# A change to a kernel

A Trainium2 kernel in raw Bass. Each change is traced through the code before it is run; then its result is given, and at the end why.

## The inputs

From the reference program:

~~~python
D_MODEL = 2048
BATCH = 1
SEQ = 256
DEPTH = 1
DEC_BATCH = 8
DEC_SEQ = 4
PAST_LEN = 1024
PAGE_SIZE = 128
HEAD_DIM = 128
N_MIX_HEADS = D_MODEL // HEAD_DIM
MEM_HEADS = 4
FOX_HEADS = (N_MIX_HEADS - MEM_HEADS) // 2
HGRN_HEADS = N_MIX_HEADS - MEM_HEADS - FOX_HEADS
FOX_W = FOX_HEADS * HEAD_DIM
HGRN_W = HGRN_HEADS * HEAD_DIM
MEM_W = MEM_HEADS * HEAD_DIM
MIX_W = FOX_W + HGRN_W + MEM_W
IN_W = 3 * FOX_W + FOX_HEADS + 4 * HGRN_W + MEM_W
MEM_TOKENS = 256
Q_BLOCK = 128
HGRN_CHUNK = 64
N_GROUPS = 4
EXPERTS_PER_GROUP = 8
N_EXPERTS = N_GROUPS * EXPERTS_PER_GROUP
EXPERT_FF = D_MODEL // 4
TOP_K = 2
MOE_BLOCK = 128
EPS = 1e-6
FOX_FORGET_BIAS = 2.0
kernel_name = 'hymba_fox_hgrn2_hier_moe_step'
~~~

The reference program's inputs, by name, type and shape:

~~~text
x_prompt: float32 [1, 256, 2048]
x_sample: float32 [8, 4, 2048]
cache_fox_k: float32 [1, 80, 128, 6, 128]
cache_fox_v: float32 [1, 80, 128, 6, 128]
cache_fox_logf: float32 [1, 80, 128, 6]
cache_mem_k: float32 [1, 8, 256, 4, 128]
cache_mem_v: float32 [1, 8, 256, 4, 128]
state_hgrn: float32 [1, 8, 6, 128, 128]
page_table: int32 [8, 8]
mem_prompt: float32 [1, 256, 2048]
g_attn_norm: float32 [1, 2048]
w_in: float32 [1, 2048, 5894]
b_fox_f: float32 [1, 6]
g_fox_q: float32 [1, 128]
g_fox_k: float32 [1, 128]
lb_logits: float32 [2, 768]
g_hgrn_out: float32 [1, 128]
g_mem_norm: float32 [1, 2048]
w_mem_kv: float32 [1, 2048, 1024]
g_mem_q: float32 [1, 128]
g_mem_k: float32 [1, 128]
w_out: float32 [1, 2048, 2048]
g_ffn_norm: float32 [1, 2048]
w_router_group: float32 [1, 2048, 4]
b_router_group: float32 [1, 4]
w_router_expert: float32 [1, 2048, 32]
b_router_expert: float32 [1, 32]
w_gate_e: float32 [1, 32, 2048, 512]
w_up_e: float32 [1, 32, 2048, 512]
w_down_e: float32 [1, 32, 512, 2048]
~~~

## The kernel

This version passes the check below. Parts that the changes do not touch are left out, as marked.

~~~python
from contextlib import ExitStack
import concourse.bass as bass
from concourse import mybir
D = 2048
P = 128
KC = D // P
SEQ = 256
NB, NL = 8, 4
NS = NB * NL
T = SEQ + NS
TILES = [(0, P), (P, P), (SEQ, NS)]
MEM = 256
HF, HG, HM = 6, 6, 4
# ... lines 14 to 16 left out
NPG, PG = 8, 128
# ... lines 18 to 26 left out
SCALE = float(P) ** -0.5
# ... lines 28 to 39 left out
def build(nc, x_prompt, x_sample, cache_fox_k, cache_fox_v, cache_fox_logf, cache_mem_k, cache_mem_v,
# ... lines 41 to 46 left out
    ALU, ACT, AX = mybir.AluOpType, mybir.ActivationFunctionType, mybir.AxisListType
# ... lines 48 to 51 left out
    w_kv_d = w_mem_kv[0].rearrange("(k p) n -> p k n", p=P)
# ... lines 53 to 65 left out
    with ctx:
# ... lines 67 to 71 left out
        ident = sb("ident", [P, P])
# ... lines 73 to 83 left out
        cols = sb("cols", [P, 65])
        eps_t = sb("eps_t", [P, 1])
        one_t = sb("one_t", [P, 1])
        lbw = sb("lbw", [P, 6, HG])
        gq = sb("gq", [P, 5])
        ssq = sb("ssq", [P, 8])
        rstd = sb("rstd", [P, 8])
        b_f = sb("b_f", [HF, 1])
        G_ATT, G_MEM, G_FFN = cols[:, 0:KC], cols[:, KC:2 * KC], cols[:, 2 * KC:3 * KC]
        g_fq, g_fk, g_hn, g_mq, g_mk = (cols[:, 48 + n:49 + n] for n in range(5))
        lb0, lb1 = cols[:, 53:59], cols[:, 59:65]
# ... lines 95 to 107 left out
        CAT = RAW + NBLK * T
        MRAW = CAT + KC * T
        MTOK = MRAW + 8 * MEM
        TOK = MTOK + 2 * 1024
        WORK = TOK + 9 * FW
# ... lines 113 to 115 left out
        junk = view(CAT, D)
        junk_dve = view(CAT + D, D)
# ... lines 118 to 120 left out
        memT = view(TOK, KC, MEM)
        ktok, vtok = (view(TOK + n * 3 * FW, 3, FW) for n in range(2))
        xT = view(WORK, KC, T)
        wslot = [view(WORK + KC * T + n * KC * 384, KC, 384) for n in range(2)]
# ... lines 125 to 204 left out
        g_ffn_r = sb("g_ffn_r", [P, KC])
# ... lines 206 to 262 left out
        lfpages = view(MTOK, PG * HF)[0:NB * NPG]
# ... lines 264 to 272 left out
        PS = ctx.enter_context(nc.psum_tensor("PS", [P, 8, 512], f32))
        consts_set = sem("consts_set")
        rows_in = sem("rows_in")
        cols_filled = sem("cols_filled")
        cols_set = sem("cols_set")
        gains_set = sem("gains_set")
        tok_in = [sem(f"tok_in{n}") for n in range(5)]
        ssq_clear = sem("ssq_clear")
        ssq_done = sem("ssq_done")
        sqrt_done = sem("sqrt_done")
        scaled = sem("scaled")
        tT_filled = sem("tT_filled")
        tT_drained = sem("tT_drained")
        w_in_slot = [sem(f"w_in_slot{n}") for n in range(2)]
        wff_in = sem("wff_in")
        blk_filled = sem("blk_filled")
        blk_drained = sem("blk_drained")
# ... lines 290 to 304 left out
        lfpages_in = sem("lfpages_in")
        lfp_filled = sem("lfp_filled")
        lfp_drained = sem("lfp_drained")
# ... lines 308 to 362 left out
        lb_diff = sem("lb_diff")
# ... lines 364 to 397 left out
        k_in = tok_in + [sem(f"k_in{n}") for n in range(5, NPG)]
# ... lines 399 to 401 left out
        kt_act = sem("kt_act")
        kt_dve = sem("kt_dve")
        q_clear = sem("q_clear")
        q_set = sem("q_set")
        d_scored = sem("d_scored")
# ... lines 407 to 412 stand in the diff
        d_oc = sem("d_oc")
        d_ot = sem("d_ot")
        d_t = sem("d_t")
        d_tc = sem("d_tc")
        d_pv = sem("d_pv")
        d_out = sem("d_out")
        dve_step = sem("dve_step")
        NORM = [(mem_tok_in[:, 0], P, 3), (mem_tok_in[:, 1], P, 4),
                (x_tok[:, 0], P, 0), (x_tok[:, 1], P, 1), (x_tok[:, 2], NS, 2)]
# ... lines 422 to 428 stand in the diff
        NORMS += [(cat[:, 6 + h, :], T, 4) for h in range(HG)]
        NB0 = len(NORMS)
        NORMS += [(raw[:, MQ + h, :], T, 2) for h in range(HM)]
        assert NN == len(NORMS) and NA == 16
        SUMS = [range(4 * q, 4 * q + 4) for q in range(4)] + [range(NA, NA + 4), range(NA + 4, NA + 6), range(NB0, NN)]
# ... lines 434 to 437 left out
        def by_token_fills(dst, b0):
            return [(dst[0:n, t, h0 * P:(h0 + m) * P], n, [raw[:, b0 + h, t0:t0 + n] for h in range(h0, h0 + m)])
                    for t, (t0, n) in enumerate(TILES) for h0, m in ((0, 4), (4, 2))]
# ... lines 441 to 458 left out
        def width(u):
            fox, h, qb = UNITS[u]
            return (qb + 1) * P if fox else MEM
# ... lines 462 to 471 left out
        def _(sp):
            for n, d in ((0, mem_tok_d[0]), (1, mem_tok_d[1])):
                sp.dma_start(NORM[n][0], d).then_inc(tok_in[n], 16)
            sp.dma_start(rows[0:16, :], g_attn_norm[0].rearrange("(k p) -> k p", p=P)).then_inc(rows_in, 16)
            sp.dma_start(rows[16:32, :], g_mem_norm[0].rearrange("(k p) -> k p", p=P)).then_inc(rows_in, 16)
            sp.dma_start(rows[32:48, :], g_ffn_norm[0].rearrange("(k p) -> k p", p=P)).then_inc(rows_in, 16)
# ... lines 478 to 488 stand in the diff
            sp.dma_start(wslot[0][:, :, 0:256], w_kv_d[:, :, 768:1024]).then_inc(w_in_slot[0], 16)
            hg0 = FF_COL + HF
            with sp.Fori(0, 3) as g:
                sp.wait_ge(blk_filled, g * 6 + 6)
                sp.dma_start(wslot[1][:, :, 0:2 * P], w_in_d[:, :, ds(g * 2 * P + hg0, 2 * P)]).then_inc(w_in_slot[1], 16)
                sp.dma_start(wslot[1][:, :, 2 * P:3 * P], w_in_d[:, :, ds(g * 2 * P + (hg0 + FW), P)]).then_inc(w_in_slot[1], 16)
                sp.wait_ge(blk_filled, g * 6 + 8)
                sp.dma_start(wslot[0][:, :, 0:P], w_in_d[:, :, ds(g * 2 * P + (hg0 + FW + P), P)]).then_inc(w_in_slot[0], 16)
                sp.dma_start(wslot[0][:, :, P:3 * P], w_in_d[:, :, ds(g * 2 * P + (hg0 + 2 * FW), 2 * P)]).then_inc(w_in_slot[0], 16)
            for half in (1, 0):
                sp.wait_ge(blk_filled, 26 - 2 * half)
                for k in (0, KC // 2):
                    sp.dma_start(wslot[half][:, k:k + KC // 2, :], w_in_d[:, k:k + KC // 2, 384 * (1 - half):384 * (2 - half)]).then_inc(w_in_slot[half], 16)
            for i in range(2):
                for half in (1, 0):
                    sp.wait_ge(blk_filled, 6 * i + 32 - 3 * half)
                    col = (i + 1) * FW + 384 * (1 - half)
                    sp.dma_start(wslot[half], w_in_d[:, :, col:col + 384]).then_inc(w_in_slot[half], 16)
            mq0, gt0 = IN_W - MW, IN_W - MW - FW
            sp.wait_ge(blk_filled, 41)
            sp.dma_start(wslot[1], w_in_d[:, :, mq0:mq0 + 384]).then_inc(w_in_slot[1], 16)
            sp.wait_ge(blk_filled, 44)
            sp.dma_start(wslot[0][:, :, 0:P], w_in_d[:, :, mq0 + 384:mq0 + 512]).then_inc(w_in_slot[0], 16)
            sp.dma_start(wslot[0][:, :, P:3 * P], w_in_d[:, :, gt0:gt0 + 2 * P]).then_inc(w_in_slot[0], 16)
            sp.wait_ge(blk_filled, 47)
            sp.dma_start(wslot[1], w_in_d[:, :, gt0 + 2 * P:gt0 + 5 * P]).then_inc(w_in_slot[1], 16)
            no = 0
            sp.wait_ge(tk_drained, NTF)
            for dst_p, dst_s, src in ((fox_k_p, fox_k_s, ktok), (fox_v_p, fox_v_s, vtok)):
                sp.dma_start(dst_p[0, 0].rearrange("(a t) h d -> t a (h d)", t=P), src[:, 0:2, :]).then_inc(out_done, 16)
                sp.dma_start(dst_s[0].rearrange("b l h d -> (b l) (h d)"), src[0:NS, 2, :]).then_inc(out_done, 16)
# ... lines 520 to 529 left out
            def load_key_page(b, g, first=False):
# ... lines 531 to 533 left out
                sp.dma_start(kpage[g], k_pages[ds(page, 1)].rearrange("g t n -> t (g n)")).then_inc(k_in[g], 16)
# ... lines 535 to 539 left out
            sp.dma_start(wslot[0][:, :, 0:P], w_in_d[:, :, gt0 + 5 * P:gt0 + 6 * P]).then_inc(w_in_slot[0], 16)
# ... lines 541 to 559 left out
            for t, (t0, n) in enumerate(TILES):
# ... lines 561 to 568 left out
            def load_unit(p, g, x):
                src = (w_gate_r, w_up_r, w_down_r)[g // 2]
                sp.dma_start(group_unit(g, x).rearrange("p (k n) -> p k n", n=src.shape[4]),
                             src[ds(p * XQ + x, 1), g % 2].rearrange("e p k n -> p (e k) n")).then_inc(group_in[g % 3], 16)
            def load_last_unit(x):
                sp.dma_start(group_unit(GROUPS - 1, x)[:, 0:D], w_down_q[(QUADS - 1) * XQ + x, 2]).then_inc(group_in[2], 16)
            def load_last_columns():
                for c in range(4):
                    cols = slice(c * 512, (c + 1) * 512)
                    for x in range(XQ):
                        sp.dma_start(group_unit(GROUPS - 1, x)[:, D + c * 512:D + (c + 1) * 512],
                                     w_down_q[(QUADS - 1) * XQ + x, 3, :, cols]).then_inc(last_in[c], 16)
# ... lines 581 to 617 left out
            def expert_loads(e, first=False):
                for c in range(2):
                    cols = slice(c * 256, (c + 1) * 256)
                    if not first:
                        sp.wait_ge(mg_filled, e * 4 + (2 * c - 2))
                    for q in range(2):
                        sp.dma_start(wg_u[c][:, 8 * q:8 * q + 8, :],
                                     w_gate_r[ds(e, 1), q, :, :, cols].rearrange("e p k n -> p (e k) n")).then_inc(unit_in[2 * c], 16)
                    if not first:
                        sp.wait_ge(mu_filled, e * 4 + (2 * c - 2))
                    for q in range(2):
                        sp.dma_start(wu_u[c][:, 8 * q:8 * q + 8, :],
                                     w_up_r[ds(e, 1), q, :, :, cols].rearrange("e p k n -> p (e k) n")).then_inc(unit_in[2 * c + 1], 16)
                for c in range(2):
                    cols = slice(c * 1024, (c + 1) * 1024)
                    if not first:
                        sp.wait_ge(md_filled, e * NPART + (6 * c - 5))
                    sp.dma_start(wd_u[c], w_down_d[ds(e, 1), :, :, cols].rearrange("e p k n -> p (e k) n")).then_inc(unit_in[4 + c], 16)
# ... lines 636 to 649 left out
        def _(pool):
            n_set = 0
            def fill(ap, v):
                nonlocal n_set
                pool.memset(ap, v).then_inc(consts_set, 1)
                n_set += 1
            def pick(ap, op, value, base, pattern, cm):
                nonlocal n_set
                pool.wait_ge(consts_set, n_set)
                pool.affine_select(out=ap, in_=ap, compare_op=op, fill=value, base=base, pattern=pattern,
                                   channel_multiplier=cm).then_inc(consts_set, 1)
                n_set += 1
            fill(ident[:, :], 0.0)
            fill(ones[:, :], 1.0)
            pick(ident[:, :], ALU.not_equal, 1.0, 0, [[-1, P]], 1)
            fill(eps_t[:, :], EPS)
            fill(one_t[:, :], 1.0)
# ... lines 667 to 690 left out
            assert n_set == N_CONSTS, n_set
            pool.dma_start(ptab[:, :], page_table.rearrange("b (g a) -> (b g) a", a=1)).then_inc(ptab_in, 16)
            pool.wait_ge(ptab_in, 16)
            pool.indirect_dma_start(out=lfpages, out_offset=None, in_=logf_d,
                                    in_offset=bass.IndirectOffsetOnAxis(ap=ptab[:, 0:1], axis=0)).then_inc(lfpages_in, 16)
            pool.wait_ge(lfp_filled, 1)
# ... lines 697 to 740 left out
                    load_values(i * 2 + (u + 2), u)
            pool.wait_ge(d_pv, NB - 1)
            load_mem_values(NB - 1)
            pool.wait_ge(wo_drained, KC)
            pool.memset(h_scaled[:, 2, :], 0.0).then_inc(consts_set, 1)
# ... lines 746 to 767 stand in the diff
                act.wait_ge(blk_filled, j + 1)
                act.activation(mraw[:, j, :], PS[:, j, 0:MEM], ACT.Copy).then_inc(blk_drained, 1)
            for n, j in enumerate(ORDER):
                act.wait_ge(blk_filled, 8 + n + 1)
                act.activation(raw[:, 6 * (n // 2) + n % 2, :], PS[:, j, 0:T], ACT.Copy).then_inc(blk_drained, 1)
            def group_prep(g, hq, hf, hi):
                act.wait_ge(blk_drained, g * 6 + 14)
# ... lines 775 to 777 left out
                act.activation(gW[0], hf, ACT.Sigmoid, scale=-1.0)
                act.activation(gV, hi, ACT.Copy).then_inc(hg_prep, 1)
            with act.Fori(0, 2) as g:
                group_prep(g, raw[:, ds(g * 2 + HQ, 2), :], raw[:, ds(g * 2 + HFG, 2), :], raw[:, ds(g * 2 + HI, 2), :])
                for n, j in enumerate(ORDER):
                    act.wait_ge(blk_filled, g * 6 + (14 + n + 1))
                    act.activation(raw[:, ds(g * 2 + (6 * (n // 2) + n % 2 + 2), 1), :], PS[:, j:j + 1, 0:T], ACT.Copy).then_inc(blk_drained, 1)
            group_prep(2, raw[:, HQ + 4:HQ + 6, :], raw[:, HFG + 4:HFG + 6, :], raw[:, HI + 4:HI + 6, :])
            for n, j in enumerate(ORDER):
                act.wait_ge(blk_filled, 26 + n + 1)
                act.activation(raw[:, FQ + n, :], PS[:, j, 0:T], ACT.Copy).then_inc(blk_drained, 1)
            def block_out(n):
                act.wait_ge(blk_filled, LAST0 + n + 1)
                act.activation(raw[:, LAST[n], :], PS[:, n % 2, 0:T], ACT.Copy).then_inc(blk_drained, 1)
            def square(n):
                src, w, g = NORMS[n]
                act.activation(sq_of[SLOT[n]][:, 0:w], src, ACT.Square).then_inc(hn_sq, 1)
            act.wait_ge(parity_set, 1)
            act.wait_ge(hg_done, 4)
            for f in range(6):
                t, c, m = f // 2, (f % 2) * 4, 4 - 2 * (f % 2)
                act.wait_ge(vt_filled, f + 1)
                src = PS[:, 6 + f % 2, 0:m * P]
                if t < 2:
                    act.activation(vpar[:, 0, t, c * P:(c + m) * P], src, ACT.Copy, scale=parity[:, 0:1])
                    act.activation(vpar[:, 1, t, c * P:(c + m) * P], src, ACT.Copy, scale=parity[:, 1:2]).then_inc(vt_drained, 1)
                else:
                    act.activation(vsam[:, c * P:(c + m) * P], src[0:NS], ACT.Copy).then_inc(vt_drained, 1)
            block_out(0)
            for h in range(HG):
# ... lines 808 to 810 left out
                act.activation(ktil[:, 0:2, :], PS[:, 2, 0:2 * P].rearrange("p (a k) -> p a k", a=2), ACT.Copy)
                act.activation(ktil[0:NS, 2, :], PS[0:NS, 2, 2 * P:3 * P], ACT.Copy).then_inc(kt2_drained, 1)
                if h < 4:
                    act.wait_ge(blk_drained, LAST0 + 1)
# ... lines 815 to 818 left out
                else:
                    act.wait_ge(blk_drained, LAST0 + 2)
# ... lines 821 to 824 left out
            def tokens_out(n):
                dst, m, srcs = TOKF[n]
                act.wait_ge(tk_filled, n + 1)
                act.activation(dst, PS[0:m, TOKB[n], 0:len(srcs) * P], ACT.Copy).then_inc(tk_drained, 1)
            def roots(q):
# ... lines 830 to 832 left out
                act.activation(hn_r[:, :], PS[:, 6, 0:T], ACT.Sqrt, bias=eps_t[:, :], scale=1.0 / P).then_inc(hn_sqrt, 1)
            def unit_step(s):
                if s < NU:
# ... lines 836 to 838 left out
                    act.activation(probs[:, s % 2, 0:width(s)], PS[:, 2 + s % 2, 0:width(s)], ACT.Exp, bias=nmax[:, s % 2:s % 2 + 1],
                                   accum_out=psum_p[:, s % 2:s % 2 + 1]).then_inc(pa_exp, 1)
                if s >= 2:
                    fox, h, qb = UNITS[s - 2]
                    act.wait_ge(pa_pv, s - 1)
                    act.activation(cat[:, h if fox else 12 + h, qb * P:(qb + 1) * P], PS[:, 5, 0:P], ACT.Copy).then_inc(pa_out, 1)
            act.wait_ge(ff_filled, 1)
            act.wait_ge(wff_in, 48)
            act.activation(ff_strips, PS[:, 2, 0:T], ACT.Copy).then_inc(ff_drained, 1)
# ... lines 848 to 851 left out
            act.wait_ge(blk_drained, LAST0 + 6)
# ... lines 853 to 855 left out
            act.activation(ffz[:, :], PS[0:HF, 3, 0:T], ACT.Identity, bias=b_f[:, :]).then_inc(ff_drained, 1)
# ... lines 857 to 860 left out
            act.activation(ffw[:, :], ffw[:, :], ACT.Exp, scale=-1.0).then_inc(lf_act, 1)
            act.wait_ge(lf_act, 2)
            act.activation(ffw[:, :], ffw[:, :], ACT.Ln, bias=one_t[0:HF, :]).then_inc(lf_act, 1)
# ... lines 864 to 866 left out
            act.activation(negc[:, :], PS[0:HF, 7, 0:SEQ], ACT.Copy, scale=-1.0).then_inc(negc_set, 1)
# ... lines 868 to 877 left out
            act.activation(after_page[:, :], PS[0:NB * HF, 4, NS:NS + NPG], ACT.Copy).then_inc(decay_set, 1)
            act.wait_ge(decay_set, 1)
            for g in range(NPG):
                act.activation(decay[:, g * PG:(g + 1) * PG], PS[0:NB * HF, 2 + g // 4, (g % 4) * P:(g % 4 + 1) * P], ACT.Identity,
                               bias=after_page[:, g:g + 1]).then_inc(decay_set, 1)
# ... lines 883 to 907 left out
            act.wait_ge(blk_drained, LAST0 + 16)
# ... lines 909 to 925 left out
            act.wait_ge(blk_drained, NFILL)
            act.activation(raw[:, HGT:HGT + HG, :], raw[:, HGT:HGT + HG, :], ACT.Silu).then_inc(sig_done, 1)
            def key_out(b, i):
                act.wait_ge(kt_filled, b * KU + (i + 1))
                dst = key_unit(i)[1]
                act.activation(dst, PS[:, key_bank(b, i), :].rearrange("p (h t) -> p h t", h=dst.shape[1]), ACT.Copy).then_inc(kt_act, 1)
            def decode_exp(b):
# ... lines 933 to 935 left out
                act.activation(dprob, PS[:, 4, 0:256 + NS], ACT.Exp, bias=nmax[:, 2:3], accum_out=psum_p[:, 2:3])
                act.activation(mprob, PS[:, 5, 0:MEM], ACT.Exp, bias=nmax[:, 3:4], accum_out=psum_p[:, 3:4]).then_inc(d_exp, 1)
            def probs_out(b):
                act.wait_ge(d_t, b + 1)
                act.activation(dprobT[:, 3:5, :], PS[:, 5, 0:MEM].rearrange("p (a r) -> p a r", r=P), ACT.Copy).then_inc(d_tc, 1)
            def outputs_out(b):
# ... lines 942 to 944 left out
                act.activation(dout, PS[:, 6:8, :].rearrange("p a b -> p (a b)")[:, 0:FW + P], ACT.Copy).then_inc(d_oc, 1)
# ... lines 946 to 957 left out
            def block_squares(n):
                act.wait_ge(h_added, 3 * n + 3)
                for t, (t0, w) in enumerate(TILES):
                    if n or t:
                        act.wait_ge(h_ssq, 3 * n + t)
                    act.activation(sq_out[0:w, :], h_tok[0:w, t, n * P:(n + 1) * P], ACT.Square,
                                   accum_out=ssq_part[0:w, t, n:n + 1]).then_inc(h_ssq, 1)
            act.wait_ge(moe_prep, 1)
            for n in range(KC):
# ... lines 967 to 969 left out
                act.activation(attnT[:, n % 2, :], PS[:, n % 2, 0:T], ACT.Copy).then_inc(wo_drained, 1)
# ... lines 971 to 975 left out
            act.activation(rstd[:, 5:8], ssq[:, 5:8], ACT.Sqrt, bias=eps_t[:, :], scale=1.0 / D).then_inc(h_rstd, 1)
            act.wait_ge(h_rstd, 3)
            def scale_rows(t, w):
                act.activation(by_half(h_scaled[0:w, t, :]), in_halves(h_tok[0:w, t, :]), ACT.Copy,
                               scale=rstd[0:w, 5 + t:6 + t]).then_inc(h_scl, 1)
            scale_rows(0, P)
            for n, (o, i) in enumerate(((rw[:, :, 0:NG], rw[:, :, 0:NG]), (rw[:, :, 60:61], rw[:, :, 60:61]))):
# ... lines 983 to 985 left out
            def pair_act(p, last=False):
# ... lines 987 to 989 left out
                act.activation(hT.rearrange("p k s -> p (k s)"), PS[:, 6, :], ACT.Copy).then_inc(pair_hT, 1)
                act.wait_ge(g_filled, p + 1)
                act.activation(gate_slot[:, :], PS[:, 7, 0:T], ACT.Copy).then_inc(g_copied, 1)
                for n in range(4) if last else (0, 2):
                    act.wait_ge(yst_filled, p * 4 + (n + 1))
                    act.activation(yslot[:, n * 512:(n + 1) * 512], PS[:, YB[n], :], ACT.Copy).then_inc(yst_act, 1)
# ... lines 996 to 1000 left out
            with act.If(n_past > 0):
                with act.Fori(0, NE) as e:
                    act.wait_ge(g_filled, e + (QUADS + 1))
                    act.activation(gbc[:, :], PS[:, 6, 0:T], ACT.Copy).then_inc(g_copied, 1)
# ... lines 1005 to 1008 left out
        @block.vector
        def _(dve):
            steps = [0]
            def step(ins):
                steps[0] += 1
# ... lines 1014 to 1034 stand in the diff
                dst, g = (memT, G_MEM) if n < 2 else (xT, G_ATT)
                t0 = (n if n < 2 else n - 2) * P
                dve.wait_ge(tT_filled, f + 1)
                dve.tensor_tensor(dst[:, c:c + m, t0:t0 + w], fill_out(f, w),
                                  g[:, c:c + m].rearrange("p (c a) -> p c a", a=1).to_broadcast([P, m, w]),
# ... lines 1040 to 1057 stand in the diff
                step(dve.tensor_tensor(lfs[:, g, :, :], lfs[:, g + 1, :, :], lfp[:, g + 1, :, :], ALU.add))
            dve.wait_ge(lb_exp, 1)
            step(dve.tensor_tensor(lbw[:, 0, :], lbw[:, 2, :], lbw[:, 3, :], ALU.add))
            step(dve.reciprocal(lbw[:, 1, :], lbw[:, 0, :]))
            dve.tensor_tensor(LB, lbw[:, 2, :], lbw[:, 1, :], ALU.mult).then_inc(lb_set, 1)
            dve.tensor_tensor(LB1, lbw[:, 3, :], lbw[:, 1, :], ALU.mult).then_inc(lb_set, 1)
            for n in range(2):
                dve.tensor_reduce(parity[:, n:n + 1], chunk_of[:, :].rearrange("p (a b) -> p b a", b=2)[:, n, :], AX.X, ALU.add)
            dve.tensor_reduce(strip_sum[:, :], ident[:, :].rearrange("p (a b) -> p b a", a=4), AX.X, ALU.add)
# ... lines 1067 to 1079 left out
            with dve.Fori(0, 3) as g:
# ... lines 1081 to 1087 left out
                lb1b = lbw[:, 5, hg].rearrange("p (h a) -> p h a", a=1).to_broadcast([P, 2, T])
                lbb = lbw[:, 4, hg].rearrange("p (h a) -> p h a", a=1).to_broadcast([P, 2, T])
                dve.wait_ge(hg_prep, g + 1)
                dve.scalar_tensor_tensor(out=gQ, in0=raw[:, ds(g * 2 + HQ, 2), :], scalar=SCALE, in1=gQ, op0=ALU.mult, op1=ALU.mult)
                dve.tensor_tensor(gW[0], gW[0], lb1b, ALU.mult)
                gstep(dve.tensor_tensor(gF, gF, lb1b, ALU.mult))
                gstep(dve.tensor_tensor(gF, gF, lbb, ALU.add))
                def add_distance(j):
# ... lines 1096 to 1100 left out
                    if j:
                        gstep(dve.tensor_tensor(pr(gO)[:, :, :, j:CH], pr(gO)[:, :, :, j:CH], pr(gTmp)[:, :, :, j:CH], ALU.add))
# ... lines 1103 to 1119 left out
                for j in range(NL):
                    o = gO if j == 0 else gTmp
                    ins = dve.tensor_tensor(sa(o)[:, :, :, j:NL], spacked(PS[:, 6, :], j), sa(gV)[:, :, :, 0:NL - j], ALU.mult)
# ... lines 1123 to 1127 left out
                    if j:
                        gstep(dve.tensor_tensor(sa(gO)[:, :, :, j:NL], sa(gO)[:, :, :, j:NL], sa(gTmp)[:, :, :, j:NL], ALU.add))
# ... lines 1130 to 1137 left out
                gstep(dve.tensor_tensor_scan(flat[0], flat[1], flat[2], 0.0, ALU.mult, ALU.add))
# ... lines 1139 to 1151 left out
            def add_inter(h):
                dve.wait_ge(oi_filled, h + 1)
                o = cat[:, 6 + h, CH:T]
                dve.tensor_tensor(o, o, PS[:, 7, CH:T], ALU.add).then_inc(o_added, 1)
            for h in range(HG):
# ... lines 1157 to 1163 left out
                for n in range(1, NCH):
                    ins = dve.scalar_tensor_tensor(out=states[:, n, :], in0=states[:, n - 1, :], scalar=decays[:, h, n:n + 1],
                                                   in1=delta(n), op0=ALU.mult, op1=ALU.add)
# ... lines 1167 to 1169 left out
                dve.wait_ge(os_filled, h + 1)
                ststep(dve.tensor_tensor(s_in[h % 2], s_in[h % 2], decays[:, h, NCH:NCH + NB].rearrange("p (b a) -> p b a", a=1)
                                         .to_broadcast([P, NB, P]), ALU.mult))
                for c in range(2):
                    sn = s_in[h % 2][:, 4 * c:4 * c + 4, :]
                    dve.wait_ge(ds_filled, 3 * h + 2 + c)
# ... lines 1176 to 1182 stand in the diff
            def heads_scaled(q):
                dve.wait_ge(hn_rows, q + 1)
                for a, n in enumerate(SPREAD[q]):
                    src, w, g = NORMS[n]
                    dve.scalar_tensor_tensor(out=src, in0=src, scalar=gq[:, g:g + 1], in1=PS[:, (2 if q < 4 else 6) + a, 0:w],
                                             op0=ALU.mult, op1=ALU.mult).then_inc(hn_done, 1)
            def unit_step(s):
# ... lines 1190 to 1196 left out
                if s < NU:
# ... lines 1198 to 1201 left out
                    if fox:
                        o = PS[:, 2 + s % 2, qb * P:(qb + 1) * P]
                        step(dve.tensor_tensor(o, o, causal[:, :], ALU.add))
                    dve.tensor_reduce(nmax[:, s % 2:s % 2 + 1], PS[:, 2 + s % 2, 0:width(s)], AX.X, ALU.max, negate=True).then_inc(pa_max, 1)
                    dve.wait_ge(pa_exp, s + 1)
                    step(dve.reciprocal(psum_p[:, s % 2:s % 2 + 1], psum_p[:, s % 2:s % 2 + 1]))
# ... lines 1208 to 1212 left out
            dve.scalar_tensor_tensor(out=lfT[:, :], in0=ffz[:, :], scalar=0.0, in1=ffw[:, :],
                                     op0=ALU.min, op1=ALU.subtract).then_inc(lf_done, 1)
            dve.wait_ge(lft_filled, 1)
            step(dve.tensor_copy(lftok[:, 0:2, :], PS[:, 7, 0:2 * HF].rearrange("p (t h) -> p t h", h=HF)))
# ... lines 1217 to 1254 left out
            def decode_max(b):
                dve.wait_ge(d_scored, b + 1)
                dve.tensor_reduce(part_max[:, :], PS[:, 4, 0:256 + NS], AX.X, ALU.max, negate=True).then_inc(d_max, 1)
                dve.tensor_reduce(nmax[:, 3:4], PS[:, 5, 0:MEM], AX.X, ALU.max, negate=True).then_inc(d_max, 1)
            def strips_max(b):
                dve.wait_ge(d_row, b + 2)
                dve.tensor_reduce(row_min[:, :].rearrange("p (a r) -> p a r", a=4),
                                  PS[0:1, 5, 256:384].rearrange("p (a j r) -> p a r j", a=1, j=4).to_broadcast([1, 4, 32, 4]), AX.X, ALU.min).then_inc(d_row_min, 1)
# ... lines 1263 to 1314 left out
            for n in range(KC):
                dve.wait_ge(at_filled, n + 1)
                for t, (t0, w) in enumerate(TILES):
                    o = h_tok[0:w, t, n * P:(n + 1) * P]
                    dve.tensor_tensor(o, o, PS[0:w, 2 + n % 2, t * P:(t + 1) * P], ALU.add).then_inc(h_added, 1)
# ... lines 1320 to 1328 left out
            dve.tensor_reduce(ssq[:, 5:8], ssq_part[:, :, :], AX.X, ALU.add).then_inc(h_rstd, 1)
            dve.wait_ge(h_rstd, 2)
            dve.reciprocal(rstd[:, 5:8], rstd[:, 5:8]).then_inc(h_rstd, 1)
            dve.wait_ge(h_rstd, 3)
            dve.wait_ge(lg_filled, KC + 1)
            for t, (t0, w) in enumerate(TILES):
                ins = dve.scalar_tensor_tensor(out=logits[0:w, t, :], in0=PS[0:w, 7, 64 + t * 64:64 + t * 64 + NG + NE],
# ... lines 1336 to 1356 left out
            dve.tensor_tensor(ge, gl, bc(gm, NG), ALU.subtract).then_inc(rt_sub, 1)
# ... lines 1358 to 1363 left out
            dve.tensor_tensor(dd, m2, m1, ALU.subtract).then_inc(rt_sub, 1)
            for n, o in enumerate((o1, o2)):
                c = choice[:, :, n, :].rearrange("p t (g e) -> p t g e", g=NG)
                for g in range(NG):
                    ins = dve.tensor_tensor(c[:, :, g, :], o, bc(g1[:, :, g:g + 1], EPG), ALU.mult)
            step(ins)
            dve.tensor_tensor(chosen, choice[:, :, 0, :], choice[:, :, 1, :], ALU.add).then_inc(moe_prep, 1)
            step(dve.memset(slot_of[:, :, :], 0.0))
            dve.wait_ge(consts_set, N_CONSTS + 1)
            dve.tensor_scalar(by_half(h_scaled[0:NS, 2, :]), in_halves(h_tok[0:NS, 2, :]), rstd[0:NS, 7:8], None, ALU.mult).then_inc(h_scl, 1)
# ... lines 1374 to 1376 left out
            for t, (t0, w) in enumerate(TILES):
                ins = dve.tensor_tensor(slot_of[0:w, t, :], chosen[0:w, t, :], PS[0:w, 5, t * NE:(t + 1) * NE], ALU.mult)
            ins.then_inc(slots_set, 1)
            dve.wait_ge(slots_set, 1)
            def gate_values():
# ... lines 1382 to 1386 left out
                step(dve.tensor_tensor(gb, ga, dd, ALU.mult))
                step(dve.tensor_tensor(c1g, choice[:, :, 0, :], bc(ga, NE), ALU.mult))
                step(dve.tensor_tensor(rw[:, :, 0:NE], choice[:, :, 1, :], bc(gb, NE), ALU.mult))
                for t, (t0, w) in enumerate(TILES):
                    ins = dve.tensor_tensor(gates[0:w, t, :], c1g[0:w, t, :], rw[0:w, t, 0:NE], ALU.add)
                ins.then_inc(gates_set, 1)
                dve.wait_ge(gates_set, 1)
            def pick_pair(p):
                for t in range(3):
                    ins = dve.tensor_tensor(pick_tok[:, t, :, :], iota1.rearrange("p (a s) -> p a s", a=1).to_broadcast([P, XQ, SLOTS]),
# ... lines 1397 to 1399 left out
            def gathered_out(p, parts=range(4)):
                for c in parts:
                    dve.wait_ge(xg_filled, p * 4 + (c + 1))
                    dve.tensor_tensor(xgT[:, 4 * c:4 * c + 4, :], PS[:, 2 + c, :].rearrange("p (c s) -> p c s", s=P),
                                      g_ffn_r[:, 4 * c:4 * c + 4].rearrange("p (c a) -> p c a", a=1).to_broadcast([P, 4, P]),
                                      ALU.mult).then_inc(xg_drained, 1)
            def pair_dve(p, first=False, last=False):
# ... lines 1407 to 1409 left out
                for t in range(3):
                    ins = dve.tensor_tensor(pick_gate[:, t, :, :], pick_tok[:, t, :, :],
# ... lines 1412 to 1424 left out
                for n, (t, c) in enumerate(LAST_PARTS if last else PARTS):
# ... lines 1426 to 1428 left out
                    dve.tensor_tensor(o, o, PS[0:w, 2 + n % 4, :], ALU.add).then_inc(part_added, 1)
            pick_pair(0)
            gate_values()
            step(dve.tensor_scalar(over, slot_of, float(SLOTS), None, ALU.is_gt))
            step(dve.tensor_reduce(n_over[:, 0:1], over.rearrange("p t e -> p (t e)"), AX.X, ALU.add))
# ... lines 1434 to 1444 left out
            with dve.If(n_past > 0):
                dve.wait_ge(part_added, QUADS * NPART)
                for f in range(HT_FILLS):
# ... lines 1448 to 1450 left out
                    dve.tensor_tensor(g_xnT[:, c:c + m, t0:t0 + w], ht_out(f),
                                      g_ffn_r[:, c:c + m].rearrange("p (c a) -> p c a", a=1).to_broadcast([P, m, w]),
                                      ALU.mult).then_inc(ht_drained, 1)
                for n, s in enumerate((hs_done, md_filled)):
                    dve.memset(rw[:, :, n:n + 1], 0.0).then_inc(s, 1)
                with dve.Fori(0, NE) as e:
# ... lines 1457 to 1466 left out
                    for n, (u, t, c) in enumerate(GPARTS):
                        w = TILES[t][1]
                        o = h_tok[0:w, t, u * 1024 + c * 512:u * 1024 + (c + 1) * 512]
                        dve.wait_ge(md_filled, e * NPART + (n + 2))
                        dve.tensor_tensor(o, o, PS[0:w, 4 + n % 2, :], ALU.add).then_inc(part_added, 1)
        @block.tensor
        def _(pe):
# ... lines 1474 to 1490 stand in the diff
                    last = pe.matmul(PS[0:m, bank, 0:w], wt[:, k, c:c + m], rhs[:, k, :], start=(k == 0), stop=(k == KC - 1))
# ... lines 1492 to 1519 stand in the diff
                pe.wait_ge(qw_ready, g * CH + min(j + 1, CH))
                pe.wait_ge(intra_used, g * 17 + max(j, 1))
                rhs = gQW[j % 2].rearrange("p h t -> p (h t)")[:, 0:2 * NCH * (CH - j)] if j < CH else gS
# ... lines 1523 to 1529 stand in the diff
                        def between(k, b=b):
                            at = ({7: 0, 10: 1, 13: 2} if b == 1 else {3: 0, 7: 1, 11: 2, 13: 3}).get(k)
                            if b and at is not None and (at < 3 or b >= 4):
                                intra(g, 3 * (b - 1) + max(b - 4, 0) + at)
                        project(3 * half + n, T, xT, wslot[half], n * P, between=between)
            def values_by_token(f):
# ... lines 1536 to 1539 left out
                for a in range(m):
                    last = pe.transpose(PS[0:w, 6 + f % 2, a * P:(a + 1) * P], raw[:, HI + c + a, t0:t0 + w], ident[:, :])
                last.then_inc(vt_filled, 1)
            def keys_by_token(h):
                if h:
                    pe.wait_ge(ds_used, 3 * (h - 1) + 1)
                for t, (t0, w) in enumerate(TILES):
                    last = pe.transpose(PS[0:w, 2, t * P:(t + 1) * P], raw[:, HFG + h, t0:t0 + w], ident[:, :])
# ... lines 1548 to 1578 left out
            def forget_strips():
                pe.wait_ge(wff_in, 48)
# ... lines 1581 to 1597 left out
            def roots_spread(q):
# ... lines 1599 to 1603 left out
                for a, n in enumerate(SPREAD[q]):
                    j, r, w = STRIP[n], ROW[n], NORMS[n][1]
                    strip_j = slice(32 * j, 32 * j + 32)
                    last = pe.matmul(PS[:, (2 if q < 4 else 6) + a, 0:w], ident[strip_j, 32 * j + r:32 * j + r + 1].to_broadcast([32, P]),
# ... lines 1608 to 1610 left out
            def tokens_out(n):
# ... lines 1612 to 1618 left out
                if n == 6:
                    pe.wait_ge(blk_drained, LAST0 + 12)
# ... lines 1621 to 1647 left out
            def unit_step(s):
                if s < NU:
# ... lines 1650 to 1660 left out
                    if fox:
                        last = pe.matmul(o, ident[0:HF, h:h + 1].to_broadcast([HF, P]), negc[:, 0:width(s)], start=False, stop=True)
                    last.then_inc(pa_scored, 1)
                if 1 <= s <= NU:
# ... lines 1665 to 1668 left out
                    for a in range(width(u) // P):
                        last = pe.transpose(PS[:, 4, a * P:(a + 1) * P], probs[:, u % 2, a * P:(a + 1) * P], ident[:, :])
# ... lines 1671 to 1740 left out
            def last_block(n):
                def between(k):
                    if n < 8:
                        states_between(n, k)
                    elif n < 12:
                        norms_between(n, k)
                    else:
                        units_between(n, k)
# ... lines 1749 to 1755 stand in the diff
                last_block(n)
            pe.wait_ge(blk_drained, NFILL)
            pe.wait_ge(hn_done, NN)
            pe.wait_ge(pa_out, NU)
            def key_in(b, i):
                pages = key_unit(i)[0]
                for g in pages:
                    pe.wait_ge(k_in[g], b * 16 + (32 if g < 5 else 16))
                if not pages:
                    pe.wait_ge(mk_loaded, b * 16 + 16)
                if b or i >= 4:
                    pe.wait_ge((kt_act, kt_dve)[i % 2], b * (KU // 2) + (i // 2 - 1))
                for a in range(4):
                    if len(pages) == 1:
                        src = kpage[pages[0]][:, a * P:(a + 1) * P]
                    elif pages:
                        src = kpage[pages[a % 2]][:, (4 + a // 2) * P:(5 + a // 2) * P]
                    else:
                        h = 2 * (i - 12) + a // 2
                        src = mk_in[:, a % 2, h * P:(h + 1) * P]
                    last = pe.transpose(PS[:, key_bank(b, i), a * P:(a + 1) * P], src, ident[:, :])
# ... lines 1777 to 1779 left out
            def decode_scores(b):
# ... lines 1781 to 1801 left out
                for j in range(HM):
                    last = pe.matmul(PS[strip(j), 5, 0:MEM], q_mem[:, j, :], mkeysT[:, j, :], start=True, stop=True)
                last.then_inc(d_scored, 1)
            def max_row(b):
                pe.wait_ge(d_max, 3 * b + 2)
                pe.transpose(PS[0:1, 5, 256:384], part_max[:, :], ident[:, :]).then_inc(d_row, 1)
# ... lines 1808 to 1811 left out
            def probs_in(b):
                pe.wait_ge(d_exp, b + 1)
                pe.matmul(PS[:, 4, 385:386], same_row, psum_p[:, 2:3], start=True, stop=True)
                for a in range(2):
                    pe.transpose(PS[:, 4, a * P:(a + 1) * P], dprob[:, a * P:(a + 1) * P], ident[:, :])
                pe.transpose(PS[0:NS, 4, 256:384], dprob[:, 256:256 + NS], ident[:, :])
                for a in range(2):
                    last = pe.transpose(PS[:, 5, a * P:(a + 1) * P], mprob[:, a * P:(a + 1) * P], ident[:, :])
                last.then_inc(d_t, 1)
            def decode_values(b):
# ... lines 1822 to 1826 left out
                for a in range(2):
                    for n, (c, w) in enumerate(((0, 512), (512, 256))):
# ... lines 1829 to 1831 left out
                for j, (n, c, w) in enumerate(((0, 0, 256), (0, 256, 256), (1, 512, 128), (1, 640, 128))):
# ... lines 1833 to 1933 left out
            def pair_pe(p, first=False, last_pair=False):
# ... lines 1935 to 1969 left out
                for k in range(FB):
                    if last_pair and k >= 2:
                        src = hS[:, k * P:(k + 1) * P]
                    else:
                        src = hS[:, :].rearrange("p (q f k) -> p q k f", q=2, k=2)[:, k // 2, k % 2, :]
# ... lines 1975 to 2054 left out
N_CONSTS = 29
# ... lines 2056 to 2079 left out
~~~

## The check

Each version is built for the chip and then run in the instruction-level simulator with its race detector on. The run must end, and the outputs must be finite and agree with the reference within bounds. A version can fail by a data race, a semaphore race, a deadlock, NaN or inf, wrong values, a read of memory that it has not written, or a refusal by the build. The simulator fills memory that was never written with NaN and refuses most reads of bytes that still belong to an earlier tile. The race detector takes semaphore waits and drains, with what follows from them, as order. Queue order serves between TensorE's matmuls and transposes, except in the row-tile case below; on another engine it does not order a compute instruction's write after an earlier compute instruction's read, whatever the distance. It also counts as data races, when nothing orders them, two engines on one PSUM bank and 32-partition quadrant, reads included; two matmuls from different row tiles of one tiling mode into one bank and quadrant; and two Pool instructions in which different Q7 cores both read or both write the same 16 partitions, the cores being counted from each operand's start partition. A wait on an engine's compute instruction covers its earlier compute instructions. Most reads of SBUF or PSUM bytes last written under another tensor's name are refused, padding included.

## Change 1, to the kernel above

~~~diff
--- before.py
+++ after.py
@@ -407,6 +407,7 @@
         v_in, V_IN0 = (v_loaded, s_loaded[0]), (0, 16 * HG // 2)
         mv_loaded, MV0 = s_loaded[1], 16 * HG // 2
         d_row, d_row_min, d_spread = lb_diff, lb_exp, ssq_clear
+        mem1_rcp = gains_set
         d_max = sem("d_max")
         d_exp = sem("d_exp")
         d_rcp = sem("d_rcp")
@@ -422,7 +423,8 @@
         FILLS = [(n, c, 4) for n in range(4) for c in range(0, KC, 4)] + [(4, 0, KC)]
         def fill_out(f, w):
             n, c, m = FILLS[f]
-            return PS[:, f % 8, :].rearrange("p (c t) -> p c t", c=m)[:, :, 0:w]
+            bank = f if f < 8 else 3 + (f - 8) % 5
+            return PS[:, bank, :].rearrange("p (c t) -> p c t", c=m)[:, :, 0:w]
         NORMS = [(raw[:, FQ + h, :], T, 0) for h in range(HF)] + [(raw[:, FK + h, :], T, 1) for h in range(2)] + \
                 [(mraw[:, h, :], MEM, 3) for h in range(HM)] + [(raw[:, FK + h, :], T, 1) for h in range(2, HF)]
         NA = len(NORMS)
@@ -478,11 +480,12 @@
             for n, g in enumerate((g_fox_q, g_fox_k, g_hgrn_out, g_mem_q, g_mem_k)):
                 sp.dma_start(rows[48 + n:49 + n, :], g).then_inc(rows_in, 16)
             sp.dma_start(rows[53:65, :], lb_logits.rearrange("l (h p) -> (l h) p", p=P)).then_inc(rows_in, 16)
-            sp.dma_start(wslot[0], w_kv_d[:, :, 0:384]).then_inc(w_in_slot[0], 16)
-            sp.dma_start(g_ffn_r[:, :].rearrange("p (q k) -> p q k", q=2), g_ffn_norm[0].rearrange("(q p k) -> p q k", q=2, p=P)).then_inc(wff_in, 16)
+            for k in (0, KC // 2):
+                sp.dma_start(wslot[0][:, k:k + KC // 2, :], w_kv_d[:, k:k + KC // 2, 0:384]).then_inc(w_in_slot[0], 16)
             for n in range(3):
                 sp.dma_start(NORM[2 + n][0][0:NORM[2 + n][1]], x_tok_d[n]).then_inc(tok_in[2 + n], 16)
             sp.dma_start(wslot[1], w_kv_d[:, :, 384:768]).then_inc(w_in_slot[1], 16)
+            sp.dma_start(g_ffn_r[:, :].rearrange("p (q k) -> p q k", q=2), g_ffn_norm[0].rearrange("(q p k) -> p q k", q=2, p=P)).then_inc(wff_in, 16)
             sp.dma_start(b_f[:, :], b_fox_f.rearrange("a h -> h a")).then_inc(wff_in, 16)
             sp.dma_start(w_ff, w_in_d[:, :, FF_COL:FF_COL + HF]).then_inc(wff_in, 16)
             sp.wait_ge(blk_filled, 3)
@@ -746,22 +749,18 @@
         @block.scalar
         def _(act):
             act.wait_ge(consts_set, 5)
+            act.activation(rstd[:, 7:8], one_t[:, :], ACT.Sqrt)
             act.wait_ge(ssq_clear, 1)
-            for group in ((0, 1), (2, 3, 4)):
-                for n in group:
-                    src, m, c = NORM[n]
-                    if n == 1:
-                        continue
-                    if n == 2:
-                        act.wait_ge(consts_set, N_CONSTS)
-                    act.wait_ge(tok_in[n], 16)
-                    if n:
-                        act.wait_ge(ssq_done, n)
-                    act.activation(junk[0:m, :], src[0:m], ACT.Square, accum_out=ssq[0:m, c:c + 1]).then_inc(ssq_done, 1)
-                for n in group:
-                    src, m, c = NORM[n]
-                    act.wait_ge(ssq_done, n + 1)
-                    act.activation(rstd[0:m, c:c + 1], ssq[0:m, c:c + 1], ACT.Sqrt, bias=eps_t[0:m, :], scale=1.0 / D).then_inc(sqrt_done, 1)
+            for n, (src, m, c) in enumerate(NORM):
+                if n == 2:
+                    act.wait_ge(consts_set, N_CONSTS)
+                act.wait_ge(tok_in[n], 16)
+                act.activation(junk[0:m, :], src[0:m], ACT.Square, accum_out=ssq[0:m, c:c + 1]).then_inc(ssq_done, 1)
+                act.wait_ge(ssq_done, n + 1)
+                act.activation(rstd[0:m, c:c + 1], ssq[0:m, c:c + 1], ACT.Sqrt, bias=eps_t[0:m, :], scale=1.0 / D).then_inc(sqrt_done, 1)
+                if n == 1:
+                    act.wait_ge(mem1_rcp, 1)
+                    act.activation(src, src, ACT.Copy, scale=rstd[:, c:c + 1]).then_inc(scaled, 1)
             act.wait_ge(lb_diff, 1)
             act.activation(lbw[:, 2:4, :], lbw[:, 0:2, :], ACT.Exp).then_inc(lb_exp, 1)
             for j in range(8):
@@ -1014,21 +1013,6 @@
                 ins.then_inc(dve_step, 1)
                 dve.wait_ge(dve_step, steps[0])
             dve.memset(ssq[:, :], 1.0).then_inc(ssq_clear, 1)
-            dve.wait_ge(tok_in[1], 16)
-            step(dve.tensor_tensor(junk_dve[:, :], NORM[1][0], NORM[1][0], ALU.mult))
-            dve.wait_ge(ssq_done, 1)
-            dve.tensor_reduce(ssq[:, 4:5], junk_dve[:, :], AX.X, ALU.add).then_inc(ssq_done, 1)
-            dve.wait_ge(cols_filled, 1)
-            dve.tensor_copy(cols[:, :], PS[:, 7, 0:65]).then_inc(cols_set, 1)
-            dve.wait_ge(cols_set, 1)
-            dve.tensor_scalar(gq[:, 0:1], g_fq, SCALE, None, ALU.mult).then_inc(gains_set, 1)
-            dve.tensor_scalar(gq[:, 2:3], g_mq, SCALE, None, ALU.mult).then_inc(gains_set, 1)
-            dve.tensor_copy(gq[:, 1:2], g_fk).then_inc(gains_set, 1)
-            dve.tensor_copy(gq[:, 3:4], g_mk).then_inc(gains_set, 1)
-            dve.tensor_copy(gq[:, 4:5], g_hn).then_inc(gains_set, 1)
-            step(dve.tensor_tensor(lbw[:, 2, :], lb0, lb1, ALU.max))
-            dve.tensor_tensor(lbw[:, 0, :], lb0, lbw[:, 2, :], ALU.subtract)
-            dve.tensor_tensor(lbw[:, 1, :], lb1, lbw[:, 2, :], ALU.subtract).then_inc(lb_diff, 1)
             def drain(f):
                 n, c, m = FILLS[f]
                 w = NORM[n][1]
@@ -1040,18 +1024,32 @@
                                   ALU.mult).then_inc(tT_drained, 1)
             for n, (src, m, c) in enumerate(NORM):
                 dve.wait_ge(sqrt_done, n + 1)
-                step(dve.reciprocal(rstd[0:m, c:c + 1], rstd[0:m, c:c + 1]))
-                dve.tensor_scalar(src[0:m], src[0:m], rstd[0:m, c:c + 1], None, ALU.mult).then_inc(scaled, 1)
                 if n == 1:
+                    dve.reciprocal(rstd[:, c:c + 1], rstd[:, c:c + 1]).then_inc(mem1_rcp, 1)
                     for f in range(8):
                         drain(f)
+                else:
+                    step(dve.reciprocal(rstd[0:m, c:c + 1], rstd[0:m, c:c + 1]))
+                    dve.tensor_scalar(src[0:m], src[0:m], rstd[0:m, c:c + 1], None, ALU.mult).then_inc(scaled, 1)
+                if n == 0:
+                    dve.wait_ge(cols_filled, 1)
+                    dve.tensor_copy(cols[:, :], PS[:, 7, 0:65]).then_inc(cols_set, 1)
+                    dve.wait_ge(cols_set, 1)
                 if n >= 3:
                     for f in range(4 * n - 4, 4 * n):
                         drain(f)
             drain(16)
+            dve.tensor_scalar(gq[:, 0:1], g_fq, SCALE, None, ALU.mult).then_inc(gains_set, 1)
+            dve.tensor_scalar(gq[:, 2:3], g_mq, SCALE, None, ALU.mult).then_inc(gains_set, 1)
+            dve.tensor_copy(gq[:, 1:2], g_fk).then_inc(gains_set, 1)
+            dve.tensor_copy(gq[:, 3:4], g_mk).then_inc(gains_set, 1)
+            dve.tensor_copy(gq[:, 4:5], g_hn).then_inc(gains_set, 1)
+            step(dve.tensor_tensor(lbw[:, 2, :], lb0, lb1, ALU.max))
+            dve.tensor_tensor(lbw[:, 0, :], lb0, lbw[:, 2, :], ALU.subtract)
+            dve.tensor_tensor(lbw[:, 1, :], lb1, lbw[:, 2, :], ALU.subtract).then_inc(lb_diff, 1)
             dve.wait_ge(lfp_filled, 1)
             dve.tensor_copy(lfp[:, :, :, :].rearrange("p g b h -> p h b g"),
-                            PS[:, 6, 0:HF * 64].rearrange("p (h b g) -> p h b g", h=HF, b=NB)).then_inc(lfp_drained, 1)
+                            PS[:, 7, 0:HF * 64].rearrange("p (h b g) -> p h b g", h=HF, b=NB)).then_inc(lfp_drained, 1)
             dve.wait_ge(lfp_drained, 1)
             step(dve.memset(lfs[:, NPG - 1, :, :], 0.0))
             for g in range(NPG - 2, -1, -1):
@@ -1176,7 +1174,7 @@
                     dve.tensor_tensor(sn, sn, PS[:, 6, :].rearrange("p (b v) -> p b v", b=4), ALU.add).then_inc(ds_used, 1)
             add_inter(HG - 1)
             dve.memset(psum_p[:, :], 0.0).then_inc(lfs_done, 1)
-            dve.wait_ge(gains_set, 5)
+            dve.wait_ge(gains_set, 6)
             def reciprocals(q):
                 dve.wait_ge(hn_sqrt, q + 1)
                 dve.reciprocal(hn_r[:, :], hn_r[:, :]).then_inc(hn_rcp, 1)
@@ -1474,17 +1472,19 @@
             pe.wait_ge(consts_set, N_CONSTS)
             pe.wait_ge(rows_in, 144)
             pe.transpose(PS[:, 7, 0:65], rows[:, :], ident[0:65, 0:65]).then_inc(cols_filled, 1)
-            pe.wait_ge(cols_set, 1)
             def tokens_transposed(f):
                 n, c, m = FILLS[f]
                 src, w, _ = NORM[n]
                 pe.wait_ge(scaled, n + 1)
-                if f >= 8:
-                    pe.wait_ge(tT_drained, f - 7)
+                if f >= 13:
+                    pe.wait_ge(tT_drained, f - 4)
                 for a in range(m):
                     last = pe.transpose(fill_out(f, w)[:, a, :], src[0:w, (c + a) * P:(c + a + 1) * P], ident[0:w, 0:w])
                 last.then_inc(tT_filled, 1)
-            for f in range(8):
+            for f in range(4):
+                tokens_transposed(f)
+            pe.wait_ge(cols_set, 1)
+            for f in range(4, 8):
                 tokens_transposed(f)
             def project(bank, w, rhs, wt, c, m=P, between=None):
                 for k in range(KC):
@@ -1492,28 +1492,43 @@
                     if between is not None and k < KC - 1:
                         between(k)
                 last.then_inc(blk_filled, 1)
+            def pages_transposed():
+                pe.wait_ge(lfpages_in, 16)
+                pe.wait_ge(tT_drained, 13)
+                pages_h = lfpages.rearrange("g (t h) -> g h t", h=HF)
+                for h in range(HF):
+                    last = pe.transpose(PS[:, 7, h * 64:(h + 1) * 64], pages_h[:, h, :], ident[0:64, 0:64])
+                last.then_inc(lfp_filled, 1)
+            def tokens_between(j, k):
+                if j == 0:
+                    if k == 7:
+                        pe.wait_ge(w_in_slot[0], 32)
+                    if k % 4 == 3:
+                        pe.wait_ge(tT_drained, 5 + (k + 1) // 4)
+                if j == 1 and k in (3, 6, 9, 12):
+                    tokens_transposed(7 + k // 3)
+                if j == 2 and k in (2, 5, 8, 11, 13):
+                    tokens_transposed(12 + k // 3)
+                if j == 3 and k == 8:
+                    pages_transposed()
             def project_memory(j):
-                if j % 3 == 0:
-                    pe.wait_ge(w_in_slot[(j // 3) % 2], 16 * (1 + j // 6))
-                project(j, MEM, memT, wslot[(j // 3) % 2], (j % 3) * P)
-            pe.wait_ge(tT_drained, 8)
-            for j in range(3):
-                project_memory(j)
-            pe.wait_ge(blk_drained, 3)
-            for f in range(8, len(FILLS)):
-                tokens_transposed(f)
-            pe.wait_ge(tT_drained, 17)
-            pe.wait_ge(lfpages_in, 16)
-            pages_h = lfpages.rearrange("g (t h) -> g h t", h=HF)
-            for h in range(HF):
-                last = pe.transpose(PS[:, 6, h * 64:(h + 1) * 64], pages_h[:, h, :], ident[0:64, 0:64])
-            last.then_inc(lfp_filled, 1)
-            pe.wait_ge(lfp_drained, 1)
-            for j in range(3, 8):
+                if j == 0:
+                    pe.wait_ge(w_in_slot[0], 16)
+                    pe.wait_ge(tT_drained, 5)
+                if j == 3:
+                    pe.wait_ge(w_in_slot[1], 16)
+                if j == 6:
+                    pe.wait_ge(w_in_slot[0], 48)
+                if 3 <= j < 7:
+                    pe.wait_ge(tT_drained, 11 + j)
+                if j == 7:
+                    pe.wait_ge(lfp_drained, 1)
+                project(j, MEM, memT, wslot[(j // 3) % 2], (j % 3) * P, between=lambda k: tokens_between(j, k))
+            for j in range(8):
                 project_memory(j)
             pe.wait_ge(blk_drained, 8)
             for half in (1, 0):
-                pe.wait_ge(w_in_slot[half], 64 - 16 * half)
+                pe.wait_ge(w_in_slot[half], 80 - 32 * half)
                 for n in range(3):
                     project(3 * half + n, T, xT, wslot[half], n * P)
             def intra(g, j):
@@ -1523,7 +1538,7 @@
                 pe.matmul(PS[:, 6 + j % 2, 0:rhs.shape[1]], ones[:, :], rhs, start=True, stop=True).then_inc(intra_filled, 1)
             with pe.Fori(0, 3) as g:
                 for half in (1, 0):
-                    pe.wait_ge(w_in_slot[half], g * 32 + (96 - 16 * half))
+                    pe.wait_ge(w_in_slot[half], g * 32 + (112 - 32 * half))
                     for n in range(3):
                         b = ORDER.index(3 * half + n)
                         pe.wait_ge(blk_drained, g * 6 + (8 + b + 1))
@@ -1749,7 +1764,7 @@
                 pe.wait_ge(blk_drained, LAST0 + max(n - 1, 0))
                 slot = 1 - n // 3 % 2
                 if n % 3 == 0:
-                    loads = (160, 176, 176, 192, 192, 224, 208, 240)[n // 3]
+                    loads = (160, 192, 176, 208, 192, 240, 208, 256)[n // 3]
                     pe.wait_ge(w_in_slot[slot], loads)
                 project(n % 2, T, xT, wslot[slot], n % 3 * P, between=between)
             for n in range(NLAST):
~~~

### Trace

1. The hunks, in order.
 - `mem1_rcp = gains_set` aliases a semaphore.
 - `fill_out`: fills 8..16 go to banks 3..7 cyclically.
 - SP: the first `wslot[0]` load becomes two half loads, each +16 on `w_in_slot[0]`. The `g_ffn_r` load moves later on `wff_in`.
 - ACT: a dummy Sqrt into `rstd[:, 7:8]`, one uniform norm loop, and scaling of NORM[1] by ACT.
 - DVE: the squares of NORM[1] are removed. The `cols` copy goes after n = 0. The gains and `lb_diff` work goes after `drain(16)`. The lfp copy reads bank 7.
 - DVE: the `gains_set` wait becomes 6.
 - PE: the fill gate is `f >= 13`, and the `cols_set` wait moves after fill 3.
 - PE: fills and page transposes go between projection matmuls, with new waits before j = 0 and j = 3..7.
 - PE: the `w_in_slot` thresholds after `project_memory` change in three places.

2. `gains_set`. The first increment is the DVE reciprocal of n = 1. The other five come after `drain(16)`, total 6, which matches `wait_ge(gains_set, 6)`. ACT waits for 1. Could a later increment meet it? DVE reaches those only after `tT_filled` 5, which needs `scaled` 2 from ACT, which comes after that wait. Closed.

3. `scaled`. DVE gives 1 (n = 0). ACT gives 2 after `mem1_rcp`, which covers DVE's earlier instruction. DVE gives 3 (n = 2) after `drain(7)`, which needs fill 7, which waited for `scaled` 2. All three are ordered.
 `rstd` column 4 goes ACT Sqrt, `sqrt_done` 2, DVE reciprocal, `mem1_rcp`, ACT Copy. The in-place Copy follows the Square that read `src`, since ACT waited for `ssq_done` 2. Closed.

4. Dummy Sqrt. It reads `one_t`. The order ident, ones, pick, eps_t, one_t makes it the fifth increment, and `wait_ge(consts_set, 5)` covers it. Column 7 is not one of NORM's columns 3, 4, 0, 1, 2. ACT itself rewrites `rstd[:, 5:8]` much later, after many waits. `ssq_done` now runs 1..5 by ACT alone, with a wait for n+1 before each Sqrt. Closed.

5. Fill banks. Fills 8, 9, 10, 11, 12 go to banks 3, 4, 5, 6, 7, and 13, 14, 15, 16 go to 3, 4, 5, 6. Fill 13 waits for `tT_drained` 9, so fill 8 is out. Fill 16 waits for 12, so fill 11 is out.
 Fills 8..12 have no drained wait of their own. Are banks 3..7 free? Within j = 0 the waits at k = 3, 7, 11 are 6, 7, 8, so fills 0..7 are drained before j = 1. The `cols` transpose in bank 7 is read before `cols_set`, which PE awaits before fill 4. Closed.

6. The schedule of `tokens_between`. For j = 1, k = 3, 6, 9, 12 gives fills 8, 9, 10, 11. For j = 2, k = 2, 5, 8, 11, 13 gives 12, 13, 14, 15, 16. Each fill appears once. Fill 16 has m = 16 and 512/16 = 32 columns, which equals NS.

7. Deadlock? Fill 8 needs `scaled` 3, which DVE gives after `drain(7)`; fill 7 is already issued. Fill 12 needs `scaled` 4, given before `drain(8)`. Fill 13 needs 9 drained, and DVE drains 8..11 at n = 3. Fill 16 needs `scaled` 5, which precedes `drain(12)`. DVE at n = 0 waits for `cols_filled`, which PE issues before any fill. ACT waits for `lb_diff` after `drain(16)`, and PE no longer waits for `blk_drained` 3. No cycle shows.

8. Projection banks. j = 0 writes bank 0 after 5 drained; j = 1 and 2 follow 8 drained. j = 3, 4, 5, 6 wait for 14, 15, 16, 17, which are exactly fills 13, 14, 15, 16 out of banks 3, 4, 5, 6.
 The page transposes in bank 7 wait for 13, so fill 12 is out, and j = 7 waits for `lfp_drained`. ACT reads bank j only after `blk_filled`, and `blk_drained` 8 guards the next round. DVE's read of bank 7 meets no other engine there. Closed.

9. `memT`. Fills 0..3 cover tokens 0..127, and fills 4..7 cover chunks 0-3, 4-7, 8-11, 12-15 of tokens 128..255. At j = 0, k = 0 needs 5 drained, k = 4 needs 6, k = 8 needs 7 and k = 12 needs 8, each awaited just before. xT starts at WORK and `memT` at TOK with 4096 of 6912 elements, so earlier xT writes do not touch it. Closed.

10. Later `w_in_slot` counts. Slot 0: 32 from the halves, 48 with columns 768:1024, then 80 after SP's g = 0. The first group waits for `80 - 32 * half`, giving 48 for slot 1 and 80 for slot 0. The PE loop at g = 0 waits for 80 and 112, and at g = 2 for 144 and 176. In `last_block`, slot 0 rises from 176, 192, 224, 240 to 192, 208, 240, 256, while slot 1 stays. Each slot-0 value printed rises by 16. `wff_in` still totals 48 and is awaited at 48.

11. The first slot-0 wait. SP issues `for k in (0, KC // 2): sp.dma_start(wslot[0][:, k:k + KC // 2, :], ...).then_inc(w_in_slot[0], 16)`, two DMAs back to back with no wait between. PE does `pe.wait_ge(w_in_slot[0], 16)` at j = 0, then runs matmuls k = 0..7 on the first half, and waits for 32 only at k = 7. Does 16 mean that the first half has landed?
 The Trainium skill, in "DMA: Bandwidth & Descriptors", says that completion is not FIFO per issuing engine, and that two DMAs in flight on one semaphore let a lower threshold be filled partly by the later DMA's engine increments. So 16 can be reached from a mix of both halves' increments, while chunks 0..7 are still being written.

12. Does something else order the pair? `tT_drained` 5 depends on tokens, rows and constants. NORM[0], NORM[1] and the rows are issued before the weights. None of these waits names either half load. The x_tok loads come after both, but PE has no wait on them before j = 0 (fills 0..4 need n = 0 and 1 only). Nothing orders the halves.

13. Is the pattern tolerated in printed code that passes? The two-piece loads at `for half in (1, 0)` are awaited by their full sum: slot 1 goes 112 + 32 = 144 and PE waits for 144. `rows_in` is awaited at its total of 144. The token loads have one semaphore each. The old slot-0 wait for 16 had one DMA in flight, the next being gated by `blk_filled` 3. The new wait is a partial threshold over two concurrent DMAs, a different kind from these. It is a wait that different increments can meet. The read of chunks 0..7 is a possible data race behind it.

14. Weighing. Banks, drain counts, aliased semaphores and later thresholds close. The one fault is at `pe.wait_ge(w_in_slot[0], 16)`, the first weight wait, present on every schedule as a missing order even if the first half lands first in practice. Values would then likely be right, so the forecast is a report about the semaphore itself, with the read of `wslot[0]` as its consequence. The remaining doubt is whether the detector takes two DMAs of one queue as completing in order.

Verdict before the run: it fails with a semaphore race (chance of passing: 15 in 100).

### Result

The version failed with a semaphore race.

~~~text
SemaphoreRace: PE (I-4336) waits for semaphore $116 w_in_slot0 >= 16, which can be met by SP (I-63) (incremented it to 16) and also by SP (I-64) (incremented it to 32): on hardware the wait may pass after either.
~~~

## Trying a fix

Step 11 found this fault: SP (I-63) and SP (I-64) are the two half loads of `wslot[0]`, and PE (I-4336) is the wait for 16 on $116. The second half must start only after the first's 16 increments; an SP wait supplies that and keeps PE's early start.

~~~diff
--- before.py
+++ after.py
@@ -481,8 +481,9 @@
                 sp.dma_start(rows[48 + n:49 + n, :], g).then_inc(rows_in, 16)
             sp.dma_start(rows[53:65, :], lb_logits.rearrange("l (h p) -> (l h) p", p=P)).then_inc(rows_in, 16)
-            for k in (0, KC // 2):
-                sp.dma_start(wslot[0][:, k:k + KC // 2, :], w_kv_d[:, k:k + KC // 2, 0:384]).then_inc(w_in_slot[0], 16)
+            sp.dma_start(wslot[0][:, 0:KC // 2, :], w_kv_d[:, 0:KC // 2, 0:384]).then_inc(w_in_slot[0], 16)
             for n in range(3):
                 sp.dma_start(NORM[2 + n][0][0:NORM[2 + n][1]], x_tok_d[n]).then_inc(tok_in[2 + n], 16)
+            sp.wait_ge(w_in_slot[0], 16)
+            sp.dma_start(wslot[0][:, KC // 2:KC, :], w_kv_d[:, KC // 2:KC, 0:384]).then_inc(w_in_slot[0], 16)
             sp.dma_start(wslot[1], w_kv_d[:, :, 384:768]).then_inc(w_in_slot[1], 16)
             sp.dma_start(g_ffn_r[:, :].rearrange("p (q k) -> p q k", q=2), g_ffn_norm[0].rearrange("(q p k) -> p q k", q=2, p=P)).then_inc(wff_in, 16)
~~~

The second half's increments now follow the 16 that PE counts, so they are safe even though unordered with PE's own wait. The totals 32, 48 and 80 stay. SP waits only for its own load, so no cycle arises, and the token loads between the halves have their own semaphores. The remaining risk is a second fault in the left-out lines or in the moved bank and fill schedule, hidden behind the first report. Chance of passing: 85 in 100.

The patched version passed the check.

The run confirms that the message is gone and no other fault appears; the patched version was not run on a chip. The patch cures the fault and keeps PE's early start on k = 0..7. It gives up the overlap of the two half loads, and SP's later loads queue behind the new wait. "The second half must start only after the first's 16 increments" is too strong: a separate semaphore per half would also serve.

## Why change 1 failed

The rule is in the Trainium skill, "DMA: Bandwidth & Descriptors": a DMA's engines increment separately, so two DMAs in flight on one semaphore can fill a lower threshold together. A chip could therefore read first-half weights that have not landed (not run). Before the change, one DMA filled the slot, and the next load on that semaphore stood behind `sp.wait_ge(blk_filled, 3)`.

The trace in hindsight. Steps 11 to 13 decided it and hold: the partial count has two sources, no other wait names either load, and the two-piece loads elsewhere are awaited at their full sum. The doubt in step 14, whether the detector takes two DMAs of one queue as completing in order, is settled: it does not. The patched version keeps the banks, drain counts, `gains_set` count and fill schedule of steps 2 to 9 and the slot thresholds of step 10, and its pass supports them under the simulator.

To carry over. When one load is split into several DMAs on one semaphore so that compute can start on the first piece, check each wait below the full sum: with the pieces in flight together, of that semaphore's counts only the full sum shows that any one piece has landed. Give a piece awaited early a semaphore of its own, or issue the next piece behind a wait for it.
